# A change to a kernel

A Trainium2 kernel in raw Bass. Each change is traced through the code before it is run; then its result is given, and at the end why.

## The inputs

From the reference program:

~~~python
D_MODEL = 1024
BATCH = 1
SEQ = 512
DEPTH = 1
DEC_BATCH = 8
DEC_SEQ = 8
PAST_LEN = 2048
PAGE_SIZE = 128
A_GROUPS = ((128, 1), (512, 4), (2048, 16))
A_HEADS = 4
A_HEAD_DIM = 128
A_QKV = len(A_GROUPS) * A_HEADS * A_HEAD_DIM
A_OUT = A_HEADS * A_HEAD_DIM
Q_BLOCK = 128
R_HEADS = 4
R_KEY_DIM = 128
R_VAL_DIM = 256
R_QK = R_HEADS * R_KEY_DIM
R_V = R_HEADS * R_VAL_DIM
R_CHUNK = 128
ROPE_BASE = 10000.0
EPS = 1e-5
NEG_INF = -1e30
DEEPNORM_ALPHA = (2 * DEPTH) ** 0.25
DEEPNORM_BETA = (8 * DEPTH) ** -0.25
SPLIT_SIZES = (A_QKV, A_QKV, A_QKV, A_OUT, R_QK, R_QK, R_V, R_V, D_MODEL, D_MODEL)
D_IN = sum(SPLIT_SIZES)
SPLIT_POINTS = tuple(int(s) for s in np.cumsum(SPLIT_SIZES)[:-1])
kernel_name = 'dilated_retention_hybrid_step'
_drawn_inputs = setup_inputs
def setup_inputs(seed: int = 0) -> dict:
    key = jax.random.key(seed)
    ks = jax.random.split(key, 16)
    f32 = jnp.float32
    x_prompt = jax.random.normal(ks[0], (BATCH, SEQ, D_MODEL), f32)
    x_sample = jax.random.normal(ks[1], (DEC_BATCH, DEC_SEQ, D_MODEL), f32)
    caches = [jax.random.normal(ks[2 + g], (DEC_BATCH, min(w, PAST_LEN), 2, A_HEADS, A_HEAD_DIM), f32)
              for g, (w, _) in enumerate(A_GROUPS)]
    state_ret = 0.5 * jax.random.normal(ks[5], (DEC_BATCH, R_HEADS, R_KEY_DIM, R_VAL_DIM), f32)
    offs = np.concatenate([[0], np.cumsum(SPLIT_SIZES)])
    col_scale = np.ones((D_IN,), np.float32)
    col_scale[offs[2]:offs[3]] = DEEPNORM_BETA
    col_scale[offs[6]:offs[7]] = DEEPNORM_BETA
    w_in = jax.random.normal(ks[6], (D_MODEL, D_IN), f32) * (D_MODEL ** -0.5) * jnp.asarray(col_scale)
    w_pa = jax.random.normal(ks[7], (A_OUT, D_MODEL), f32) * (A_OUT ** -0.5) * DEEPNORM_BETA
    w_pb = jax.random.normal(ks[8], (R_V, D_MODEL), f32) * (R_V ** -0.5) * DEEPNORM_BETA
    w_o = jax.random.normal(ks[9], (D_MODEL, D_MODEL), f32) * (D_MODEL ** -0.5) * DEEPNORM_BETA
    gn_g = 1.0 + 0.02 * jax.random.normal(ks[10], (R_V,), f32)
    ln_g = 1.0 + 0.02 * jax.random.normal(ks[11], (D_MODEL,), f32)
    ln_b = 0.02 * jax.random.normal(ks[12], (D_MODEL,), f32)
    return {'x_prompt': x_prompt, 'x_sample': x_sample,
            'cache_kv_w128': caches[0], 'cache_kv_w512': caches[1], 'cache_kv_w2048': caches[2],
            'state_ret': state_ret,
            'w_in': w_in, 'w_pa': w_pa, 'w_pb': w_pb, 'w_o': w_o,
            'gn_g': gn_g, 'ln_g': ln_g, 'ln_b': ln_b}
def setup_inputs(seed=0):
    import zlib
    import numpy as np
    out = dict(_drawn_inputs(seed))
    spreads = {}
    factors = {}
    for name, (base, spread) in spreads.items():
        noise = np.random.default_rng([zlib.crc32(name.encode()), seed]).standard_normal(out[name].shape)
        drawn = base * np.exp(spread * noise) if base else spread * noise
        out[name] = jnp.asarray(drawn.astype(out[name].dtype))
    for name, factor in factors.items():
        out[name] = (out[name] * factor).astype(out[name].dtype)
    return out
~~~

## The kernel

This version passes the check below. Parts that the changes do not touch are left out, as marked.

~~~python
import math
from contextlib import ExitStack
import numpy as np
import concourse.bass as bass
from concourse import mybir
F32 = mybir.dt.float32
F32R = mybir.dt.float32r
ALU = mybir.AluOpType
ACT = mybir.ActivationFunctionType
AX = mybir.AxisListType
P = 128
D_MODEL, D_IN = 1024, 10240
KT_N = D_MODEL // P
SEQ, DEC_B, DEC_T = 512, 8, 8
NS = DEC_B * DEC_T
# ... lines 16 to 21 left out
G, H, DH = 3, 4, 128
RH, RK, RV = 4, 128, 256
A_QKV, A_OUT = G * H * DH, H * DH
# ... lines 25 to 32 left out
SCALE = DH ** -0.5
# ... lines 34 to 37 left out
CW = 256
HW = KT_N * CW // 2
A_CH, B_CH, C_CH = 6, 2, 2
UD, TD = 5, 6
C0_B = H * A_CH
C0_C = C0_B + RH * B_CH
C0_O = C0_C + KT_N * C_CH
ZR_UNIT = 23
A_UNITS = 27
B_UNITS = 10
A_TG, B_TG = 12, 10
U_B = H * A_UNITS
TG_B = TD + H * A_TG
TB_B = H * A_TG // 2
# ... lines 52 to 57 stand in the diff
OWN_AT, FAR_AT = 2 * P, 2 * P + OWN
COLS = FAR_AT + P
Q_VARIANTS = G + 4
SLOTS = ((0, 5), (5, 9), (9, 13))
KEY_BANK = (2, 3, 0, 2, 3)
FAR_Q = DEC_T // 2
FAR_PIECE = 8
FAR_PIECES = 64 // FAR_PIECE
ND_W = (384, 384, 256, 256)
ND_O = (0, 384, 768, 1024)
BLOCKS = ((2, 1, 1), (2, 1, 1), (3, 2, 2), (3, 2, 2))
PROB_GROUP = (4, 5, 6, 8)
# ... lines 70 to 77 left out
def shape_constants():
# ... lines 79 to 84 left out
    slope = 2.0 ** (-8.0 * np.arange(1, G * H + 1) / (G * H)).reshape(G, H)
    put("slopes", np.broadcast_to(slope.T.reshape(1, G * H), (P, G * H)))
    bias = np.zeros((H, QUAD, COLS))
    near, own, far = bias[:, :DEC_T, 0:OWN_AT].reshape(H, DEC_T, 2, P), np.zeros((H, DEC_T, G, DEC_T)), bias[:, :DEC_T, FAR_AT:]
    m = np.arange(P)
    t = np.arange(DEC_T)
    for q in range(DEC_T):
        idx = (m, 4 * m + q % 4, 16 * m + q)
        for g, (w, d) in enumerate(GROUPS):
# ... lines 94 to 100 left out
    bias[:, :DEC_T, 0:OWN_AT] = near.reshape(H, DEC_T, OWN_AT)
    bias[:, :DEC_T, OWN_AT:FAR_AT] = own.reshape(H, DEC_T, OWN)
# ... lines 103 to 109 left out
    pos[:, QBLK] = PAST + np.arange(P) % DEC_T
# ... lines 111 to 120 left out
    same = (j[None, :] // DEC_T == j[:, None] // DEC_T) & (ds >= 0)
# ... lines 122 to 124 left out
    for r in range(RH):
        kd[:, r, :QBLK] = (np.exp((P - 1.0 - i) * lg[r]) * ks)[:, None]
        kd[:, r, QBLK] = np.exp((DEC_T - 1.0 - i % DEC_T) * lg[r]) * ks
    put("kdec", kd)
    put("cdec", np.broadcast_to(np.stack([np.exp(P * lg), np.exp(DEC_T * lg)], 1), (P, RH, 2)))
    put("bmask", (i[:NS, None] // DEC_T == np.arange(DEC_B)[None]).astype(np.float32))
# ... lines 131 to 143 left out
STATE_AT = (0, 4, 2, 6)
# ... lines 145 to 151 left out
class Links:
    def __init__(self, eng, sem):
        self.eng, self.sem, self.base, self.n, self.turn, self.per = eng, sem, 0, 0, None, 0
    def enter(self, turn, per):
        self.base, self.turn, self.per, self.n = self.base + self.n, turn, per, 0
    def leave(self, turns):
        assert self.n == self.per, f"links per turn: {self.n}, not {self.per}"
        self.base, self.turn, self.n = self.base + turns * self.per, None, 0
    def after(self, ins):
# ... lines 161 to 163 left out
        self.eng.wait_ge(self.sem, v if self.turn is None else self.turn * self.per + v)
def bass_hybrid_step(nc, x_prompt, x_sample, cache128, cache512, cache2048, state_ret, w_in, w_pa, w_pb, w_o,
# ... lines 166 to 170 left out
    with ExitStack() as ctx:
        def sb(name, shape, dt=F32, scope=ctx):
            return scope.enter_context(nc.sbuf_tensor(name, shape, dt))
        def sem(name):
            return ctx.enter_context(nc.semaphore(name))
        bank = [ctx.enter_context(nc.psum_tensor(f"bank{b}", [P, 512], F32)) for b in range(8)]
# ... lines 177 to 196 left out
        qts = sb("qts", [P, H * G * NS], F32, scope_ab)
        ktn = sb("ktn", [P, H * G * NS], F32, scope_ab)
# ... lines 199 to 202 left out
        kv = sb("kv", [P, QBLK, 2 * G * DH], F32, scope_a)
        ks = sb("ks", [NS, G * DH], F32, scope_a)
        vn = sb("vn", [NS, G * DH], F32, scope_a)
        kt = sb("kt", [P, G, SEQ], F32, scope_a)
        qt = sb("qt", [P, G, SEQ], F32, scope_a)
        sp_ = [sb(f"scoresp{b}", [P, 7 * P], F32, scope_a) for b in range(2)]
        pt = [sb(f"pt{b}", [P, 7 * P], F32, scope_a) for b in range(2)]
        on = sb("on", [P, QBLK, DH], F32, scope_a)
        sg = sb("sg", [P, 2, HALF], F32, scope_a)
        nd = sb("nd", [P, sum(ND_W)], F32, scope_a)
        nmax = sb("nmax", [P, QBLK], F32, scope_a)
        rsum = sb("rsum", [P, QBLK], F32, scope_a)
        rinv = sb("rinv", [P, QBLK], F32, scope_a)
        far = sb("far", [P, 64, DH], F32, scope_a)
        qdup = sb("qdup", [P, P], F32, scope_a)
        qrow = sb("qrow", [P, DH], F32, scope_a)
        fsum = sb("fsum", [P, 64], F32, scope_a)
        fscr = nc.dram_tensor("fscr", (H, DEC_T, 2 * DEC_B, 64), F32, kind="Internal").ap()
# ... lines 221 to 226 stand in the diff
        kd = sb("kd", [P, TT, RK], F32, scope_b)
        vr = sb("vr", [P, TT, RV], F32, scope_b)
        qrt = qk[:, 0:2, :].rearrange("p t e -> p (t e)")
        qkts = qk[:, 2, 0:2 * NS]
        qdt = sb("qdt", [P, SEQ], F32, scope_b)
        krt = sb("krt", [P, SEQ], F32, scope_b)
        qdm = sb("qdm", [P, DEC_B * NS], F32, scope_b)
        atts = sb("atts", [NS, NS], F32, scope_b)
        st = raw[:, :].rearrange("p (b e) -> p b e", e=RV)
# ... lines 236 to 246 stand in the diff
        rstd = sb("rstd", [P, TT], F32, scope_b)
        half = sb("half", [P, TT], F32, scope_b)
        scope_b.close()
        scope_ab.close()
        ro = rot
        uh = sb("uh", [P, KT_N, NPAIR], F32R, scope_c)
        ul = sb("ul", [P, KT_N, NTOK], F32R, scope_c)
        ybh = sb("ybh", [P, 2 * RH, NTOK], F32R, scope_c)
        ybl = sb("ybl", [P, 2 * RH, NTOK], F32R, scope_c)
        oah = sb("oah", [P, H, NTOK], F32R, scope_c)
        oal = sb("oal", [P, H, NTOK], F32R, scope_c)
# ... lines 258 to 286 left out
        tg_done = sem("tg_done")
        tg_free = [sem(f"tg_free{b}") for b in range(2)]
        score_done = sem("score_done")
        score_free = sem("score_free")
        max_done = sem("max_done")
        exp_done = sem("exp_done")
        o_done = sem("o_done")
        o_read = sem("o_read")
        k_stored, v_stored = sem("k_stored"), sem("v_stored")
        kv_out = sem("kv_out")
        states_out = sem("states_out")
        chain_out = sem("chain_out")
# ... lines 299 to 304 stand in the diff
        far_out, far_free, far_back = sem("far_out"), sem("far_free"), sem("far_back")
        key_copied, key_used = sem("key_copied"), sem("key_used")
        v_used = [sem(f"v_used{s}") for s in range(3)]
        v_done = sem("v_done")
        qm_done = sem("qm_done")
        cs_done, rows_max, rows_exp = sem("cs_done"), sem("rows_max"), sem("rows_exp")
        rows_norm = sem("rows_norm")
        cp_done, cp_read = sem("cp_done"), sem("cp_read")
        co_copied = sem("co_copied")
        ct_done, co_read = sem("ct_done"), sem("co_read")
        rot_done, kd_done, km_done = sem("rot_done"), sem("kd_done"), sem("km_done")
# ... lines 316 to 329 left out
        CREDIT = [(w_low, 2), (unit_done, 5), (unit_free, 3), (gate_free, 2), (tg_done, 6), (score_free, 1),
                  (o_read, 1), (cs_done, 1), (key_used, 1), (v_done, 1), (co_read, 1), (kv_out, 1), (states_out, 1), (chain_out, 1), (far_summed, FAR_PIECES), (far_free, 1),
                  (gt_free, 4), (br_free, 4), (br_done, 1), (u_done, 1),
                  *((x, 1) for x in (*tg_free, *rt_free, *v_used))]
        block = ctx.enter_context(nc.Block())
        def settle(eng):
            eng.sem_inc(passed, 1)
        @block.sync
        def _(sp):
            def load_half(c, s, pieces):
                sp.wait_ge(w_low, c * 2 + s + 1)
                settle(sp)
                for dst, src in pieces:
                    sp.dma_start(dst, src).then_inc(w_in_s[s], 16 * (2 // len(pieces)))
            def columns(c, offs, width, which=(0, 1)):
                for s in which:
                    dst = wraw[s].rearrange("p (k n) -> p k n", n=CW)
                    src = w_in.rearrange("(k p) n -> p k n", p=P)[:, 4 * s:4 * s + 4, :]
                    if width == CW:
                        pieces = [(dst, src[:, :, bass.ds(offs[0], CW)])]
                    else:
                        pieces = [(dst[:, :, n * width:(n + 1) * width], src[:, :, bass.ds(offs[n], width)])
# ... lines 352 to 354 left out
            for s in range(2):
# ... lines 356 to 363 left out
                columns(0, (OFF_K, OFF_K + 512), DH, (s,))
            def rows(g, b, lo, n):
                w = GROUPS[g][0]
                src = caches[g][b].rearrange("s c h d -> s (c h d)")[DEC_T:w]
                dst = kv_s[g][b].rearrange("s c h d -> s (c h d)")[0:w - DEC_T]
                sp.dma_start(dst[bass.ds(lo, n), :], src[bass.ds(lo, n), :]).then_inc(copied, 16)
            def far_keys(h, half):
                if half == 0:
                    sp.wait_ge(far_summed, h * FAR_PIECES + FAR_PIECES)
                    settle(sp)
                src = caches[2].rearrange("b (n m q) c h e -> q (b n) m c (h e)", q=16, n=2)
                for q in range(half * FAR_Q, (half + 1) * FAR_Q):
                    sp.dma_start(far[q:P:DEC_T, :, :], src[q, :, :, 0, bass.ds(h * DH, DH)])\
                        .then_inc(far_in, 16)
            def stage_a(h, last, first=False):
                cols = [(OFF_K + 1024, OFF_V), (OFF_Q, OFF_Q + 512), (OFF_Q + 1024, OFF_ZA), (OFF_V + 512, OFF_V + 1024)]
                for j, (a, b) in enumerate(cols):
                    columns(h * A_CH + (j + 1), (h * DH + a, h * DH + b), DH)
                    if j == 0 and first:
                        sp.dma_start(con[:, P:NCONST], consts[:, P:NCONST]).then_inc(con_in, 16)
                    elif j == 0:
                        rows(2, 0, h * 510, 510)
                    elif j < 3:
                        far_keys(h, j - 1)
                    else:
                        rows(2, 1, h * 510, 510)
                columns(h * A_CH + 5, (h * RV + OFF_ZR,), CW)
                rows(2, 2, h * 510, 510)
                if first:
                    rows(2, 0, 0, 510)
                if last:
                    columns(C0_B, (OFF_QR, OFF_KR), RK)
                else:
                    columns(h * A_CH + 6, (h * DH + (DH + OFF_K), h * DH + (DH + OFF_K + 512)), DH)
                for b in range(D_COPY_B, A_COPY_B - 1):
                    rows(2, b, h * 510, 510)
                for b in range(A_COPY_B - 1):
                    rows(1, b, h * 126, 126)
                    rows(0, b, h * 30, 30)
# ... lines 403 to 410 left out
            def far_scores(r):
                src = fscr.rearrange("h q x m -> h q (x m)")
                for h in range(H):
                    sp.dma_start(fars[h * QUAD:h * QUAD + DEC_T, :], src[h, :, bass.ds(r * (2 * P), 2 * P)])\
                        .then_inc(far_back, 16)
            def retention_chunk(c, r, which):
                if which == 0:
                    columns(c, (r * RK + OFF_QR, r * RK + OFF_KR), RK)
                else:
                    columns(c, (r * RV + OFF_VR,), CW)
            views = [caches[g].rearrange("b (m d) c h e -> b m d c (h e)", d=GROUPS[g][1]) for g in range(G)]
            def load_tiles(b, which, slot):
# ... lines 423 to 437 stand in the diff
                    sp.wait_ge(v_used[slot], r * 2 + (x + 1))
                    load_tiles(r * 2 + x, 1, slot)
            def own_values(r, x):
                sp.wait_ge(v_done, r * 2 + (x + 1))
                for g in range(G):
                    w = GROUPS[g][0]
                    src = kv_s[g][bass.ds(r * 2 + x, 1), w - DEC_T:w, 1, :, :].rearrange("b t h d -> (b t) (h d)")
                    sp.dma_start(vown[g * DEC_T:(g + 1) * DEC_T, :], src).then_inc(vown_in, 16)
            def gate_chunk(c, f):
                columns(c, (f * P + OFF_GA, f * P + OFF_GB), P)
            def states(r):
                sp.wait_ge(w_low, r * (2 * B_CH) + (2 * C0_B + 6))
                sp.dma_start(st[:, :, :], state_ret[:, bass.ds(r, 1), :, :].rearrange("b r d e -> d (b r) e"))\
                    .then_inc(st_in, 16)
            retention_chunk(C0_B + 1, 0, 1)
            sp.wait_ge(a_end, 4)
            sp.wait_ge(far_free, H + 1)
# ... lines 455 to 481 stand in the diff
                    settle(sp)
                    head_constants(r + 1)
                    keys(r, 2)
# ... lines 485 to 490 stand in the diff
                stage_b(r, False)
            stage_b(RH - 1, True)
            def branch_chunk(c, f):
                pa = w_pa.rearrange("(k p) n -> p k n", p=P)[:, :, bass.ds(f * P, P)]
                pb = w_pb.rearrange("(k p) n -> p k n", p=P)[:, :, bass.ds(f * P, P)]
                d = [wraw[s][:, 0:6 * P].rearrange("p (k n) -> p k n", n=P) for s in range(2)]
                load_half(c, 0, [(d[0][:, 0:4, :], pa), (d[0][:, 4:6, :], pb[:, 0:2, :])])
                load_half(c, 1, [(d[1], pb[:, 2:8, :])])
            def out_chunk(c, n):
                src = w_o.rearrange("(k p) n -> p k n", p=P)
                for s in range(2):
                    dst = wraw[s][:, :].rearrange("p (k n) -> p k n", n=CW)
                    load_half(c, s, [(dst, src[:, 4 * s:4 * s + 4, n * CW:(n + 1) * CW])])
            def stage_c(f, last):
                branch_chunk(f * C_CH + (C0_C + 1), f)
                for b in range(A_COPY_B, DEC_B):
                    rows(2, b, f * 255, 255)
# ... lines 508 to 511 left out
                for b in range(A_COPY_B, DEC_B):
                    rows(1, b, f * 63, 63)
                    rows(0, b, f * 15, 15)
# ... lines 515 to 517 left out
            for n in range(1, 4):
                out_chunk(C0_O + n, n)
                if n == 1:
# ... lines 521 to 523 left out
                    for dst, src in ((lng, ln_g), (lnb, ln_b)):
                        sp.dma_start(dst[:, :], src.rearrange("(a d) -> a d", a=1).to_broadcast([P, D_MODEL]))\
                            .then_inc(ln_in, 16)
            sp.wait_ge(copied, 16 * (H * 3 * (A_COPY_B - 1) + RH * 4 + KT_N * 3 * (DEC_B - A_COPY_B)))
        @block.gpsimd
        def _(pool):
# ... lines 530 to 536 left out
            def store_kv(h, which):
                done = k_stored if which == 0 else v_stored
                for g in range(G):
                    w = GROUPS[g][0]
                    o = (which * G + g) * DH
                    if which == 0 or g == 0:
                        lo = QBLK - 1 if g == 0 else 0
                        dst = kv_p[g][0].rearrange("(t p) c h d -> p t c h d", p=P)[:, :, which, bass.ds(h, 1), :]
                        pool.dma_start(dst.rearrange("p t h d -> p t (h d)"), kv[:, lo:QBLK, o:o + DH]).then_inc(done, 16)
                    else:
                        for a in range(2):
                            dst = kv_p[g][0].rearrange("(j p a) c h d -> p j a c h d", p=P, a=2)[:, :, a, which, bass.ds(h, 1), :]
                            pool.dma_start(dst.rearrange("p j h d -> p j (h d)"), kv[:, 2 * a:2 * a + 2, o:o + DH]).then_inc(done, 16)
                    dst = kv_s[g][:, w - DEC_T:w, which, bass.ds(h, 1), :].rearrange("b t h d -> b t (h d)")
                    src = ks[:, g * DH:(g + 1) * DH] if which == 0 else vn[:, g * DH:(g + 1) * DH]
                    pool.dma_start(dst, src).then_inc(done, 16)
            with pool.Fori(0, H) as h:
# ... lines 554 to 556 left out
                for m in range(0, 64, FAR_PIECE):
# ... lines 558 to 560 left out
                    tt(a, a, qrow[:, :].rearrange("p (a e) -> p a e", a=1).to_broadcast([P, FAR_PIECE, DH]),
# ... lines 562 to 568 left out
                settle(pool)
# ... lines 570 to 586 left out
            def rotation(r):
                pool.wait_ge(unit_free, r * B_UNITS + (3 + U_B + 5))
                settle(pool)
# ... lines 590 to 598 left out
            def retention_head(r, last):
# ... lines 600 to 603 left out
                for n in range(4):
                    pool.wait_ge(rt_free[(5 + n) % 2], r * 9 + ((5 + n) // 2 + 2))
                    settle(pool)
                    at = STATE_AT[n]
                    dst = ret_s[at:at + 2, bass.ds(r, 1), :, :].rearrange("b r d e -> d (b r) e")
                    pool.dma_start(dst, st[:, at:at + 2, :]).then_inc(st_stored, 16)
# ... lines 610 to 612 left out
                settle(pool)
# ... lines 614 to 618 left out
                settle(pool)
                own.after(pool.tensor_scalar(rstd[:, 0:QBLK], bmv[:, 0:QBLK, 1], EPS, None, ALU.add))
                own.after(tt(rstd[:, 0:QBLK], rstd[:, 0:QBLK], half[:, 0:QBLK], ALU.pow))
                settle(pool)
# ... lines 623 to 637 left out
            for x, t in enumerate(FINISHED):
# ... lines 639 to 643 left out
        def _(pe):
            def turn(out, in_):
                k = in_.shape[0]
                return pe.transpose(out, in_, ident[0:k, 0:k])
# ... lines 648 to 653 left out
            def tok(t):
                return slice(NS + t * P, NS + (t + 1) * P)
# ... lines 656 to 659 left out
            def halves(hi, lo, s):
                return [(lambda k, a=a: a[:, k, s * HALF:(s + 1) * HALF]) for a in (hi, lo)]
            xh_all = xh[:, :, NS:NPAIR]
            def tiles(hi, lo, t):
                return [(lambda k, a=a: a[:, k, tok(t)]) for a in (hi, lo)]
            def rows_of(out, pair, lo, t, par, first=0, end=KT_N):
# ... lines 666 to 668 left out
                for k in range(KT_N):
                    for n, part in enumerate(w):
# ... lines 671 to 680 left out
            for n in range(WARM):
                turn(bank[7][:, 0:P], ident)
            for k, b in X_ORDER:
                if k in (0, KT_N // 2):
                    pe.wait_ge(x_in[k // (KT_N // 2)], 16)
                if k is None:
                    pe.wait_ge(x_in[2], 16)
                    for n in range(KT_N):
                        last = turn(bank[b][:, n * NS:(n + 1) * NS], xn[0:NS, QBLK, n * P:(n + 1) * P])
                else:
# ... lines 691 to 693 left out
                    for t in range(QBLK):
                        last = turn(bank[b][:, t * P:(t + 1) * P], xn[:, t, k * P:(k + 1) * P])
# ... lines 696 to 706 left out
            def attention_head(h, begun=0):
# ... lines 708 to 719 left out
                def scores(bi):
# ... lines 721 to 723 left out
                    for g in range(G):
# ... lines 725 to 729 left out
                def probs_by_key(bi, lo=0, hi=12):
# ... lines 731 to 733 left out
                    for x in range(lo, min(nb, hi)):
# ... lines 735 to 737 left out
                        last = turn(b[:, (x % 4) * P:(x % 4 + 1) * P], sp_[bi % 2][:, x * P:(x + 1) * P])
                        if x % 4 == 3 or x == nb - 1:
                            last.then_inc(tg_done, 1)
                def output(bi):
                    pe.wait_ge(o_read, h * QBLK + (bi + 1))
                    if bi == 0:
                        pe.wait_ge(far_row, h + 1)
                        settle(pe)
                    blocks = key_blocks(bi)
                    for x, (g, k) in enumerate(blocks):
                        if x % 4 == 0:
                            group_read(group_of(bi) + x // 4)
                        last = pe.matmul(bank[2][:, 0:P], pt[bi % 2][:, x * P:(x + 1) * P],
                                         kv[:, k, (G + g) * DH:(G + g + 1) * DH], start=(x == 0), stop=(x == len(blocks) - 1))
# ... lines 752 to 774 left out
                for g in range(2):
                    b = group_free(g)
                    for t in range(QBLK):
                        last = turn(b[:, t * P:(t + 1) * P], kv[:, t, g * DH:(g + 1) * DH])
                    last.then_inc(tg_done, 1)
# ... lines 780 to 782 left out
                for t in range(QBLK):
                    last = turn(b[:, t * P:(t + 1) * P], kv[:, t, 2 * DH:3 * DH])
                last.then_inc(tg_done, 1)
                b = group_free(3)
                settle(pe)
                for g in range(G):
                    last = turn(b[:, g * NS:(g + 1) * NS], ks[:, g * DH:(g + 1) * DH])
                last.then_inc(tg_done, 1)
                chunk_ready(h * A_CH + 3)
                for u in (14, 15, 16):
                    q2_za_unit(u)
                    if u == 15:
                        pe.wait_ge(unit_free, h * A_UNITS + (3 + 15))
                        pe.wait_ge(o_read, h * QBLK + 1)
                        turn(bank[2][:, P:2 * P], qdup[:, :]).then_inc(far_turned, 1)
# ... lines 798 to 825 left out
                for n in range(2):
                    pe.wait_ge(o_read, h * QBLK + (2 * n + 3))
                    b = group_free(10 + n)
                    for x in range(2):
                        last = turn(b[:, x * P:(x + 1) * P], on[:, 2 * n + x, :])
                    last.then_inc(tg_done, 1)
            attention_head(0, EARLY)
            with pe.Fori(1, H) as h:
                attention_head(h)
            def qk_unit(n, r, u):
                natural(0, r * B_UNITS + (n + U_B + u + 2), u, u % 2)
            chunk_ready(C0_B)
            qk_unit(0, 0, 0)
            for b in range(2):
                pe.wait_ge(tg_free[b], TB_B + 1)
            pe.matmul(bank[7][:, 0:1], ident, ident[:, 0:1], start=True, stop=True).then_inc(a_end, 1)
# ... lines 842 to 862 stand in the diff
                    natural(1, r * B_UNITS + (U_B + 5 + n + 2), t, (5 + n) % 2)
                def cached_scores(x):
                    def score_tile(j):
# ... lines 866 to 873 stand in the diff
                    for j in range(2, KTILES):
                        transpose_tile(r, x, j)
                    pe.wait_ge(qm_done, r * 2 + (x + 1))
                    settle(pe)
                    for j in range(KTILES):
# ... lines 879 to 887 stand in the diff
                    pe.wait_ge(co_read, r * 2 + (x + 1))
                    settle(pe)
                    pe.wait_ge(rows_norm, r * 2 + (x + 1))
                    settle(pe)
                    for n, o in enumerate((0, P, FAR_AT)):
                        turn(bank[5][:, n * P:(n + 1) * P], srow[:, o:o + P])
                    pe.matmul(bank[5][0:QUAD, 3 * P:4 * P], srow[:, OWN_AT:OWN_AT + QUAD], ident, start=True, stop=True)\
                        .then_inc(cp_done, 1)
                def cached_output(x):
                    pe.wait_ge(cp_read, r * 2 + (x + 1))
                    settle(pe)
                    for i in range(VTILES):
                        if i == TILES:
# ... lines 901 to 914 stand in the diff
                        elif i + 1 == SLOTS[s][1]:
                            last.then_inc(v_used[s], 1)
                def cached_turn(x):
                    pe.wait_ge(co_copied, r * 2 + (x + 1))
                    settle(pe)
                    turn(bank[5][:, 0:P], srow[:, 0:P]).then_inc(ct_done, 1)
                def group(n):
                    pe.wait_ge(rt_free[n % 2], r * 9 + (n // 2 + 1))
                    return bank[6 + n % 2]
                def group_read(n):
                    pe.wait_ge(rt_free[n % 2], r * 9 + (n // 2 + 2))
                def blocks(f, n=QBLK):
                    for t in range(n):
                        last = f(t, slice(t * P, (t + 1) * P))
                    last.then_inc(rt_done, 1)
                def sample_att():
                    b = group(2)
                    settle(pe)
                    pe.matmul(b[0:NS, 0:NS], qkts[:, NS:2 * NS], qkts[:, 0:NS], start=True, stop=True).then_inc(rt_done, 1)
                def sample_output():
# ... lines 935 to 938 left out
                    settle(pe)
# ... lines 940 to 947 left out
                def sample_state_pair(n):
                    out = [group(5 + n), group(6 + n)]
                    settle(pe)
                    for x in range(2):
                        for g in range(2):
                            o = (STATE_AT[n + g] + x) * RK
                            rows = slice(g * NS // 2, (g + 1) * NS // 2)
                            i = pe.matmul(out[g][:, x * RV:(x + 1) * RV], km[rows, o:o + RK], vr[rows, QBLK, :],
# ... lines 956 to 1002 left out
                settle(pe)
                turn(b[:, 0:NS], rot[0:NS, QBLK, 0:RK])
                turn(b[:, NS:2 * NS], rot[0:NS, QBLK, RK:2 * RK]).then_inc(rt_done, 1)
                b = group(1)
                blocks(lambda t, c: turn(b[:, c], rot[:, t, 0:RK]))
# ... lines 1008 to 1010 left out
                blocks(lambda t, c: turn(b[:, c], rot[:, t, RK:2 * RK]))
# ... lines 1012 to 1033 left out
                for e in range(2):
                    b = group(14 + e)
                    blocks(lambda t, c: turn(b[:, c], ro[:, t, e * P:(e + 1) * P]))
# ... lines 1037 to 1041 left out
                for e in range(2):
                    b = group(16 + e)
                    settle(pe)
                    turn(b[:, 0:NS], ro[0:NS, QBLK, e * P:(e + 1) * P]).then_inc(rt_done, 1)
# ... lines 1046 to 1061 left out
            def feature_tile(f, begun=0):
# ... lines 1063 to 1067 left out
                for u in range(4):
# ... lines 1069 to 1072 left out
                    hi, lo, k0, n = (oah, oal, 0, H) if u < 2 else (ybh, ybl, H, 2 * RH)
                    w = [(lambda k, a=a: a[1][:, (k + k0) // 6 * HW + (k + k0) % 6 * P:][:, 0:P]) for a in (wh, wl)]
                    mm3(bank[4 + u][:, 0:HALF], w, halves(hi, lo, u % 2), n).then_inc(br_done, 1)
# ... lines 1076 to 1087 left out
            for v, (n, t) in enumerate(OUT_UNITS):
# ... lines 1089 to 1095 left out
        def _(act):
# ... lines 1097 to 1105 left out
            for n, (k, b) in enumerate(X_ORDER):
# ... lines 1107 to 1115 left out
            def attention_head(h):
                def group(n, out, in_):
                    act.wait_ge(tg_done, h * A_TG + (TD + n + 1))
# ... lines 1119 to 1132 left out
                def next_high(j):
                    at = (-4, 0, 5, 10, 14, 18)[(j + 1) % 6]
                    more = 27 if j == 5 else 0
                    high(h * A_CH + (j + 1), (j + 1) % 2,
                         lambda: act.wait_ge(unit_done, h * A_UNITS + (UD + at + more)))
# ... lines 1138 to 1157 left out
                sigmoid(24, 3)
                probs(3, 8)
                sigmoid(25, 4)
                sigmoid(26, 5)
            with act.Fori(0, H) as h:
                attention_head(h)
            act.sem_inc(a_end, 1)
            def at(a, o, *dims):
                a = a[:, o:o + 1]
                return bass.AP(tensor=a.tensor, offset=a.offset, ap=[a.ap[0], *[list(d) for d in dims]])
            def queries(r, x):
                act.wait_ge(cs_done, r * 2 + (x + 1))
# ... lines 1170 to 1179 stand in the diff
                               k[:, :, :, b, :].rearrange("p g h b t -> p g h (b t)"), ACT.Copy).then_inc(qm_done, 1)
            def key_tiles(r, x, first, end):
                for j in range(first, end):
                    if j == 0:
                        act.wait_ge(key_used, r * 2 + (x + 1))
                        settle(act)
                    act.wait_ge(tg_done, r * B_TG + (TG_B + KTILES * x + j + 1))
                    act.activation(keyt[j][:, :], bank[KEY_BANK[j]][:, :], ACT.Copy).then_inc(key_copied, 1)
            def retention_head(r, last):
                def used_b(n):
                    return lambda: act.wait_ge(unit_done, r * B_UNITS + (UD + U_B + n))
                def rows(x):
                    act.wait_ge(rows_max, r * 2 + (x + 1))
                    act.activation(srow[:, :], srow[:, :], ACT.Exp, bias=smx[:, 0:1], accum_out=smx[:, 1:2])\
                        .then_inc(rows_exp, 1)
                def cached_output(x):
                    act.wait_ge(v_done, r * 2 + (x + 2))
                    act.activation(srow[:, 0:P], bank[4][:, 0:DH], ACT.Copy).then_inc(co_copied, 1)
# ... lines 1198 to 1200 left out
                key_tiles(r, 0, 2, KTILES)
                rows(0)
# ... lines 1203 to 1207 left out
                key_tiles(r, 1, 0, KTILES)
# ... lines 1209 to 1212 left out
                rows(1)
# ... lines 1214 to 1257 left out
            for x, t in enumerate(FINISHED):
                m = P if t < QBLK else NS
                act.wait_ge(y_done, x + 1)
                dst = y_prompt[0, t * P:(t + 1) * P, :] if t < QBLK else y_sample.rearrange("b t d -> (b t) d")
                act.dma_start(dst, z[0:m, t, :]).then_inc(y_stored, 16)
            act.wait_ge(y_stored, 16 * TT)
        @block.vector
        def _(dve):
# ... lines 1266 to 1273 left out
            for n, (k, b) in enumerate(X_ORDER):
# ... lines 1275 to 1285 left out
            def attention_head(h):
# ... lines 1287 to 1289 left out
                def group(n):
                    dve.wait_ge(tg_done, h * A_TG + (TD + n + 1))
                    return bank[6 + n % 2]
                def queries(u, g, s):
                    b = unit(u)
                    if s == 0:
                        dve.tensor_scalar(qts[:, bass.ds(h * (G * NS) + g * NS, NS)], b[:, 0:NS], SCALE, None, ALU.mult)
                        if g == 2:
                            for n in range(2):
                                dve.tensor_scalar(qdup[:, :].rearrange("p (b n q) -> p b n q", q=DEC_T, n=2)[:, :, n, :],
                                                  b[:, 0:NS].rearrange("p (b q) -> p b q", q=DEC_T), SCALE, None, ALU.mult)
# ... lines 1301 to 1314 left out
                def keys_values(u, t, lo):
# ... lines 1316 to 1319 left out
                    nk = max(0, min(CW, G * DH - lo))
# ... lines 1321 to 1323 left out
                    if nk < CW:
                        parts.append((vn[:, lo + nk - G * DH:lo + CW - G * DH], nk, CW))
# ... lines 1326 to 1331 left out
                def softmax(bi):
# ... lines 1333 to 1336 left out
                    dve.wait_ge(tg_done, h * A_TG + (TD + (-4, -2, 5, 6)[bi]))
                    o = 0
                    for g in range(G):
# ... lines 1340 to 1342 left out
                        i = dve.scalar_tensor_tensor(
                            out=sp_[bi % 2][:, o:o + n], in0=nd[:, end - n:end],
                            scalar=const("slopes")[:, bass.ds(h * G + g, 1)], in1=bank[3 + g][:, 0:n],
# ... lines 1346 to 1377 left out
                dve.tensor_copy(ktn[:, bass.ds(h * (G * NS), G * NS)], b[:, 0:G * NS]).then_inc(tg_free[1], 1)
# ... lines 1379 to 1387 left out
                def far_sum(n):
                    dve.wait_ge(far_prod, h * FAR_PIECES + (n + 1))
                    if n == 0:
                        dve.wait_ge(far_free, h + 1)
                        settle(dve)
# ... lines 1393 to 1425 left out
                zr(3)
                for n in range(2):
                    b = group(10 + n)
                    o = oa[:, bass.ds(h * NTOK + (NS + 2 * n * P), 2 * P)].rearrange("p (j a) -> p j a", a=2)
                    tt(o, b[:, 0:2 * P].rearrange("p (a j) -> p j a", a=2), o, ALU.mult).then_inc(tg_free[n % 2], 1)
            with dve.Fori(0, H) as h:
                own.enter(h, 7)
                attention_head(h)
            own.leave(H)
            dve.wait_ge(tg_free[1], TB_B + 1)
            dve.sem_inc(a_end, 1)
# ... lines 1437 to 1442 stand in the diff
                b = bank[t % 2]
                if t < QBLK:
                    dve.tensor_copy(qk[:, t, :], b[:, 0:2 * RK]).then_inc(unit_free, 1)
                    return
                own.after(dve.tensor_copy(qk[0:NS, t, :], b[0:NS, 0:2 * RK]))
                tt(qk[0:NS, t, :], b[NS:P, 0:2 * RK], qk[0:NS, t, :], ALU.add).then_inc(unit_free, 1)
            projected(0, 0, 0)
            low(C0_B + 1, 1)
            for t in range(1, TT):
                projected(0, 0, t)
            oav = oa[:, :].rearrange("p (h n) -> p h n", n=NTOK)
            def retention_head(r, last):
# ... lines 1455 to 1457 left out
                def at(a, o, *dims):
                    a = a[:, o:o + 1]
                    return bass.AP(tensor=a.tensor, offset=a.offset, ap=[a.ap[0], *[list(d) for d in dims]])
                def rows(x):
                    dve.wait_ge(cs_done, r * 2 + (x + 2))
                    settle(dve)
                    tt(srow[:, 0:FAR_AT], bank[4][:, 0:FAR_AT], const("bias")[:, 0:FAR_AT], ALU.add)
                    if x == 0:
                        dve.wait_ge(far_back, r * (16 * H) + 16 * H)
                        settle(dve)
                    own.after(tt(srow[:, FAR_AT:COLS], fars[:, x * P:(x + 1) * P], const("bias")[:, FAR_AT:COLS], ALU.add))
                    dve.tensor_reduce(smx[:, 0:1], srow[:, :], AX.X, ALU.max, negate=True).then_inc(rows_max, 1)
# ... lines 1470 to 1479 stand in the diff
                    dve.tensor_scalar(srow[:, :], srow[:, :], smx[:, 2:3], None, ALU.mult).then_inc(rows_norm, 1)
                def output(x):
                    dve.wait_ge(ct_done, r * 2 + (x + 1))
                    o = oav[:, :, bass.ds(r * 16 + 8 * x, DEC_T)]
                    tt(o, at(bank[5], 0, (QUAD, H), (1, DEC_T)), o, ALU.mult).then_inc(co_read, 1)
                def values(n, ahead=0):
                    dve.wait_ge(unit_done, r * B_UNITS + (UD + U_B + 5 + n + ahead + 1))
                    b = bank[(5 + n) % 2]
                    t = (QBLK, 0, 1, 2, 3)[n]
                    if t < QBLK:
                        dve.tensor_copy(vr[:, t, :], b[:, 0:RV]).then_inc(unit_free, 1)
# ... lines 1491 to 1499 left out
                def statistics():
                    dve.wait_ge(rt_free[0], r * 9 + 8)
                    settle(dve)
                    dve.wait_ge(rt_free[1], r * 9 + 8)
                    settle(dve)
# ... lines 1505 to 1508 left out
                    settle(dve)
# ... lines 1510 to 1552 left out
                rows(0)
# ... lines 1554 to 1560 left out
                diag = bass.AP(tensor=diag.tensor, offset=diag.offset, ap=[diag.ap[0], [NS + DEC_T, DEC_B], [1, DEC_T]])
                tt(diag, b[:, 0:NS].rearrange("p (b q) -> p b q", q=DEC_T),
                   hcon[:, P:P + DEC_T].rearrange("p (a n) -> p a n", a=1).to_broadcast([P, DEC_B, DEC_T]), ALU.mult)\
# ... lines 1564 to 1584 left out
                rows(1)
# ... lines 1586 to 1622 left out
            for n, (lo, src, hi) in enumerate(halves):
                dve.wait_ge(split_h, n + 1)
                tt(lo.rearrange("p k n -> p (k n)"), src, hi.rearrange("p k n -> p (k n)").bitcast(F32), ALU.subtract)\
                    .then_inc(split_l, 1)
            def feature_tile(f, first=False):
# ... lines 1628 to 1630 left out
                for u in range(4):
# ... lines 1632 to 1634 left out
                    s = slice((u % 2) * HALF, (u % 2 + 1) * HALF)
# ... lines 1636 to 1664 left out
            for v, (n, t) in enumerate(OUT_UNITS):
# ... lines 1666 to 1690 left out
_OUTS = ([(1, SEQ, D_MODEL), (DEC_B, DEC_T, D_MODEL)] + [(1, min(w, SEQ), 2, H, DH) for w, _ in GROUPS]
         + [(1, RH, RK, RV)] + [(DEC_B, w, 2, H, DH) for w, _ in GROUPS] + [(DEC_B, RH, RK, RV)])
def kernel(**inputs):
# ... lines 1694 to 1704 left out
    for i, shape in enumerate(_OUTS):
# ... lines 1706 to 1709 left out
~~~

## The check

Each version is built for the chip and then run in the instruction-level simulator with its race detector on. The run must end, and the outputs must be finite and agree with the reference within bounds. A version can fail by a data race, a semaphore race, a deadlock, NaN or inf, wrong values, a read of memory that it has not written, or a refusal by the build. The simulator fills memory that was never written with NaN and refuses most reads of bytes that still belong to an earlier tile.

## Change 1, to the kernel above

~~~diff
--- before.py
+++ after.py
@@ -52,6 +52,7 @@
 A_COPY_B = 5
 D_COPY_B = A_COPY_B - 2
 QUAD = P // H
+TURNED = H * DEC_T
 KTILES, TILES = 5, 13
 VTILES = TILES + 1
 OWN = G * DEC_T
@@ -221,6 +222,7 @@
         scope_a.close()
         scope_b = ExitStack()
         cslot = [sb(f"cslot{s}", [P, n, H * DH], F32, scope_b) for s, n in enumerate((5, 4, 4))]
+        keyslot = sb("keyslot", [P, KTILES, H * DH], F32, scope_b)
         keyt = [sb(f"keyt{j}", [P, H * P], F32, scope_b) for j in range(KTILES)]
         qk = sb("qk", [P, TT, 2 * RK], F32, scope_b)
         rot = sb("rot", [P, TT, 2 * RK], F32, scope_b)
@@ -236,11 +238,11 @@
         schain = sb("schain", [P, QBLK, RV], F32, scope_b)
         fars = sb("fars", [P, 2 * P], F32, scope_b)
         km = sb("km", [NS, DEC_B * RK], F32, scope_b)
-        qm = sb("qm", [P, Q_VARIANTS * P], F32, scope_b)
+        qm = sb("qm", [P, Q_VARIANTS * TURNED], F32, scope_b)
         kown = sb("kown", [P, G * H * DEC_T], F32, scope_b)
         srow = sb("srow", [P, COLS], F32, scope_b)
         smx = sb("smx", [P, 4], F32, scope_b)
-        pm = sb("pm", [P, VTILES * P], F32, scope_b)
+        pm = sb("pm", [P, VTILES * TURNED], F32, scope_b)
         vown = sb("vown", [P, H * DH], F32, scope_b)
         bst = sb("bst", [P, TT, 6], F32, scope_b)
         bmv = sb("bmv", [P, TT, 2], F32, scope_b)
@@ -299,6 +301,7 @@
         cleared = sem("cleared")
         a_end, b_end = sem("a_end"), sem("b_end")
         slot_in = [sem(f"slot_in{s}") for s in range(3)]
+        key_in = sem("key_in")
         vown_in = sem("vown_in")
         far_in = sem("far_in")
         far_turned, far_row, far_prod, far_summed = sem("far_turned"), sem("far_row"), sem("far_prod"), sem("far_summed")
@@ -423,15 +426,16 @@
                 def pick(g, lo, k):
                     return views[g][bass.ds(b, 1), :, lo:lo + k, which, :].rearrange("b m d e -> m (b d) e")
                 if slot == 0:
-                    sp.dma_start(cslot[slot][:, 0:1, :], pick(0, 0, 1)).then_inc(slot_in[slot], 16)
-                    sp.dma_start(cslot[slot][:, 1:5, :], pick(1, 0, 4)).then_inc(slot_in[slot], 16)
+                    dst, landed = (keyslot, key_in) if which == 0 else (cslot[slot], slot_in[slot])
+                    sp.dma_start(dst[:, 0:1, :], pick(0, 0, 1)).then_inc(landed, 16)
+                    sp.dma_start(dst[:, 1:5, :], pick(1, 0, 4)).then_inc(landed, 16)
                 else:
                     sp.dma_start(cslot[slot][:, 0:4, :], pick(2, SLOTS[slot][0] - 5, 4)).then_inc(slot_in[slot], 32)
             def keys(r, x):
-                sp.wait_ge(v_used[0], r * 2 + (x + 1))
+                sp.wait_ge(tg_done, r * B_TG + (TG_B + KTILES * x))
                 load_tiles(r * 2 + x, 0, 0)
             def near_values(r, x):
-                sp.wait_ge(tg_done, r * B_TG + (TG_B + KTILES * x + KTILES))
+                sp.wait_ge(v_used[0], r * 2 + (x + 1))
                 load_tiles(r * 2 + x, 1, 0)
             def far_values(r, x):
                 for slot in (1, 2):
@@ -455,27 +459,27 @@
             sp.wait_ge(kd_done, 1)
             keys(0, 0)
             far_scores(0)
+            states(0)
+            near_values(0, 0)
             far_values(0, 0)
-            states(0)
             def stage_b(r, last):
-                near_values(r, 0)
+                keys(r, 1)
                 settle(sp)
                 own_values(r, 0)
                 rows(2, A_COPY_B - 1, r * 510, 255)
-                keys(r, 1)
+                rows(2, A_COPY_B - 1, r * 510 + 255, 255)
+                rows(1, A_COPY_B - 1, r * 126, 126)
                 sp.wait_ge(states_out, r + 2)
                 if last:
                     gate_chunk(C0_C, 0)
                 else:
                     settle(sp)
                     retention_chunk(r * B_CH + (C0_B + 2), r + 1, 0)
+                near_values(r, 1)
                 far_values(r, 1)
-                near_values(r, 1)
                 if not last:
                     retention_chunk(r * B_CH + (C0_B + 3), r + 1, 1)
                 own_values(r, 1)
-                rows(2, A_COPY_B - 1, r * 510 + 255, 255)
-                rows(1, A_COPY_B - 1, r * 126, 126)
                 rows(0, A_COPY_B - 1, r * 30, 30)
                 if not last:
                     sp.wait_ge(rt_free[1], r * 9 + 6)
@@ -485,6 +489,7 @@
                     sp.wait_ge(rows_max, r * 2 + 2)
                     settle(sp)
                     far_scores(r + 1)
+                    near_values(r, 2)
                     far_values(r, 2)
                     states(r + 1)
             with sp.Fori(0, RH - 1) as r:
@@ -842,21 +847,18 @@
             for u in range(1, TT):
                 qk_unit(0, 0, u)
             def transpose_tile(r, x, j):
-                for n, (lo, hi) in enumerate(SLOTS):
-                    if j == lo:
-                        pe.wait_ge(slot_in[n], r * 128 + (64 * x + 32))
-                        settle(pe)
-                    if lo <= j < hi:
-                        s, k = n, j - lo
+                if j == 0:
+                    pe.wait_ge(key_in, r * 64 + (32 * x + 32))
+                    settle(pe)
                 if j == 2:
                     pe.wait_ge(unit_free, r * B_UNITS + (3 + U_B + 5 + 4 * x))
                 if j > 2:
                     pe.wait_ge(key_copied, r * (2 * KTILES) + (KTILES * x + j - 2))
                 for h in range(H):
-                    last = turn(bank[KEY_BANK[j]][:, h * P:(h + 1) * P], cslot[s][:, k, h * DH:(h + 1) * DH])
+                    last = turn(bank[KEY_BANK[j]][:, h * P:(h + 1) * P], keyslot[:, j, h * DH:(h + 1) * DH])
                 last.then_inc(tg_done, 1)
             def quad(h):
-                return slice(h * QUAD, (h + 1) * QUAD)
+                return slice(h * QUAD, h * QUAD + DEC_T)
             def retention_head(r, last_head):
                 def value_unit(n):
                     t = (QBLK, 0, 1, 2, 3)[n]
@@ -866,8 +868,8 @@
                         pe.wait_ge(key_copied, r * (2 * KTILES) + (KTILES * x + j + 1))
                         g, variant = (0, 0) if j == 0 else (1, G + j - 1)
                         for h in range(H):
-                            o = variant * P + h * QUAD
-                            last = pe.matmul(bank[4][quad(h), g * P:(g + 1) * P], qm[:, o:o + QUAD],
+                            o = variant * TURNED + h * DEC_T
+                            last = pe.matmul(bank[4][quad(h), g * P:(g + 1) * P], qm[:, o:o + DEC_T],
                                              keyt[j][:, h * P:(h + 1) * P], start=(j < 2), stop=(j in (0, KTILES - 1)))
                         if j == KTILES - 1:
                             last.then_inc(key_used, 1)
@@ -879,9 +881,9 @@
                         score_tile(j)
                     for g in range(G):
                         for h in range(H):
-                            o, n = g * P + h * QUAD, (g * H + h) * DEC_T
+                            o, n = g * TURNED + h * DEC_T, (g * H + h) * DEC_T
                             at = OWN_AT + g * DEC_T
-                            last = pe.matmul(bank[4][quad(h), at:at + DEC_T], qm[:, o:o + QUAD], kown[:, n:n + DEC_T],
+                            last = pe.matmul(bank[4][quad(h), at:at + DEC_T], qm[:, o:o + DEC_T], kown[:, n:n + DEC_T],
                                              start=True, stop=True)
                     last.then_inc(cs_done, 1)
                 def cached_probs(x):
@@ -901,14 +903,14 @@
                             pe.wait_ge(vown_in, r * (2 * 16 * G) + 16 * G * (x + 1))
                         for n, (lo, hi) in enumerate(SLOTS):
                             if i == lo:
-                                pe.wait_ge(slot_in[n], r * 128 + (64 * x + 64) if n == 0 else r * 64 + (32 * x + 32))
+                                pe.wait_ge(slot_in[n], r * 64 + (32 * x + 32))
                                 settle(pe)
                             if lo <= i < hi:
                                 s, k = n, i - lo
                         v = vown[:, :] if i == TILES else cslot[s][:, k, :]
                         for h in range(H):
-                            o = i * P + h * QUAD
-                            last = pe.matmul(bank[4][quad(h), 0:DH], pm[:, o:o + QUAD], v[:, h * DH:(h + 1) * DH],
+                            o = i * TURNED + h * DEC_T
+                            last = pe.matmul(bank[4][quad(h), 0:DH], pm[:, o:o + DEC_T], v[:, h * DH:(h + 1) * DH],
                                              start=(i == 0), stop=(i == TILES))
                         if i == TILES:
                             last.then_inc(v_done, 1)
@@ -1170,10 +1172,10 @@
                 settle(act)
                 b = bass.ds(r * 2 + x, 1)
                 q = qts[:, :].rearrange("p (h g b q) -> p g h b q", g=G, b=DEC_B, q=DEC_T)
-                act.activation(at(qm, 0, (P, G), (QUAD, H), (1, DEC_T)), q[:, :, :, b, :].rearrange("p g h b q -> p g h (b q)"),
+                act.activation(at(qm, 0, (TURNED, G), (DEC_T, H), (1, DEC_T)), q[:, :, :, b, :].rearrange("p g h b q -> p g h (b q)"),
                                ACT.Copy)
                 q = qts[:, :].rearrange("p (h g b e j) -> p g j h b e", g=G, b=DEC_B, e=2, j=4)
-                act.activation(at(qm, G * P, (P + 1, 4), (QUAD, H), (4, 2)),
+                act.activation(at(qm, G * TURNED, (TURNED + 1, 4), (DEC_T, H), (4, 2)),
                                q[:, 1, :, :, b, :].rearrange("p j h b e -> p j h (b e)"), ACT.Copy)
                 k = ktn[:, :].rearrange("p (h g b t) -> p g h b t", g=G, b=DEC_B, t=DEC_T)
                 act.activation(kown[:, :].rearrange("p (g h t) -> p g h t", g=G, h=H),
@@ -1437,6 +1439,7 @@
             dve.wait_ge(a_end, 4)
             dve.wait_ge(gn_in, 16)
             dve.memset(qm[:, :], 0.0)
+            dve.memset(bank[4][:, :], 0.0)
             dve.memset(pm[:, :], 0.0).then_inc(cleared, 1)
             def projected(n, r, t):
                 dve.wait_ge(unit_done, r * B_UNITS + (n + UD + U_B + t + 1))
@@ -1470,10 +1473,13 @@
                 def probs(x):
                     dve.wait_ge(cp_done, r * 2 + (x + 1))
                     settle(dve)
-                    dve.tensor_copy(pm[:, 0:P], bank[5][:, 0:P])
-                    dve.tensor_copy(at(pm, P, (P + 1, 4), (QUAD, H), (4, 2)), at(bank[5], P, (1, 4), (QUAD, H), (4, 2)))
-                    dve.tensor_copy(at(pm, 5 * P, (P + 1, DEC_T), (QUAD, H)), at(bank[5], 2 * P, (1, DEC_T), (QUAD, H)))
-                    dve.tensor_copy(pm[0:OWN, TILES * P:], bank[5][0:OWN, 3 * P:]).then_inc(cp_read, 1)
+                    dve.tensor_copy(at(pm, 0, (DEC_T, H), (1, DEC_T)), at(bank[5], 0, (QUAD, H), (1, DEC_T)))
+                    dve.tensor_copy(at(pm, TURNED, (TURNED + 1, 4), (DEC_T, H), (4, 2)),
+                                    at(bank[5], P, (1, 4), (QUAD, H), (4, 2)))
+                    dve.tensor_copy(at(pm, 5 * TURNED, (TURNED + 1, DEC_T), (DEC_T, H)),
+                                    at(bank[5], 2 * P, (1, DEC_T), (QUAD, H)))
+                    dve.tensor_copy(at(pm[0:OWN, :], TILES * TURNED, (DEC_T, H), (1, DEC_T)),
+                                    at(bank[5][0:OWN, :], 3 * P, (QUAD, H), (1, DEC_T))).then_inc(cp_read, 1)
                 def normalise_rows(x):
                     dve.wait_ge(rows_exp, r * 2 + (x + 1))
                     own.after(dve.reciprocal(smx[:, 2:3], smx[:, 1:2]))
~~~

### Trace

1. Hunks in order.
- `TURNED = 32`.
- `keyslot` is added: 5×512 fp32, 10,240 B per partition.
- `qm` shrinks from 7×128 to 7×32 columns, `pm` from 14×128 to 14×32.
- `key_in` is a new semaphore.
- `load_tiles` sends slot-0 keys to `keyslot`/`key_in` and values to `cslot[0]`/`slot_in[0]`.
- `keys` and `near_values` exchange their waits (`tg_done`, `v_used[0]`).
- The SP order of `keys`, `near_values`, `far_values`, `states` and `rows` moves.
- `transpose_tile` reads `keyslot` after `key_in`.
- `quad(h)` becomes 8 partitions.
- Score, own and value matmuls take 8-column stationaries; `slot_in` counts change.
- `queries` and `probs` get new strides.
- DVE clears `bank[4]`.

2. Space. `keyslot` adds 10,240 B. `qm` gives back 7×96×4 = 2,688 B and `pm` 14×96×4 = 5,376 B. Net growth is 2,176 B per partition in `scope_b`. Many allocations of the outer scope are left out, so the total cannot be formed; a small risk stays.

3. Query layout. The first activation writes column g·32 + h·8 + t. The second starts at 96 with dims (33,4),(8,4),(4,2), giving 96 + 32j + h·8 + (j+4e). `score_tile` reads `variant * TURNED + h * DEC_T`: j=0 uses variant 0, and j=1..4 use variants 3..6. Variant 3+j' therefore holds only queries j' and j'+4, with zeros elsewhere from `memset(qm)`. The last element is 96 + 99 + 24 + 4 = 223, the end of 224 columns. Own scores read g·32 + h·8, the plain variants. These agree.

4. Probability layout. `bank[5]` holds transposed rows, with column h·32 + t per block. Tile 0 goes to h·8 + t. Tile 1+j gets column h·8 + j + 4e from (33,4),(8,4),(4,2). Tile 5+q gets 160 + 33q + 8h, so column h·8 + q. The own tile lands at 416 + h·8 + t on partitions 0..23, from 3P + h·32 + t. The last column is 447 of 448. `cached_output` reads `i * TURNED + h * DEC_T`, which matches. Slicing `pm[0:OWN, :]` before `at` keeps a 24-partition first dim on both sides. Rows 24..127 of the own tile stay zero from `memset(pm)`. All are VectorE copies from one PSUM input in fp32, with three free dims.

5. Narrow outputs. Each matmul now writes partitions 32h..32h+7, while `rows` reads `bank[4][:, 0:FAR_AT]` on all 128 and ACT reads `bank[4][:, 0:DH]`. Do partitions 8..31 of a quadrant hold anything defined? Previously zero stationary columns filled them. Now `dve.memset(bank[4][:, :], 0.0)` fills the whole bank once. The Trainium skill's PSUM page says `first_mm` clears bits and not data, and that inactive partitions of a written quadrant keep their data though their bit is set. No printed stage-B matmul later names those partitions: units use banks 0/1, key turns 2, 3, 0, row turns 5, groups 6/7. So the zeros last through every r and x. Padding scores are 0 plus the zero bias, and the padding output is 0, as before.

6. Is that memset ordered? DVE first waits `a_end` 4, after stage A, where bank 4 carried scores that DVE itself read. PE's work around `a_end` touches banks 0, 1 and 7. Bank 4's next writer is `score_tile`, behind `qm_done`, which ACT raises after writing `qm`. ACT's wait on `cleared` is in a left-out line, but `cleared` rides on the memset of `pm`, which follows the one of `bank[4]` in the strict FIFO of VectorE. The placement puts the new clear under the existing signal.

7. Accumulation. j=0 has start and stop; j=1 starts group 1 in columns 128..255 and clears bits only, leaving group 0's data. Tiles 2..4 then add. Own matmuls start separate columns after that. Values run from start at i=0 to stop at 13. Eight output columns at partitions 0/32/64/96 keep the column-tile starts legal.

8. Key handshake. `key_in` rises 32 per load; PE waits 64r + 32x + 32: 32, 64, 96, up to 256. `keys` waits `tg_done` at 10r + 54 + 5x. Stage A ends at 6 credit + 48 = 54, so `keys(0,0)` passes. `keys(0,1)` waits 59, all five transposes of x=0. `keys(0,2)` waits 64, and the next head's `keys(1,1)` waits 69. PE attaches the increment to the last turn of each tile, so the overwritten bytes have been read. Can increments of a later load meet an earlier wait? The later load is issued only after PE passed the earlier one.

9. Value handshake. `slot_in[0]` now gets 2×16 per x, slots 1 and 2 one DMA of 32: one formula, 64r + 32x + 32, fits all. `near_values` waits `v_used[0]` ≥ 2r + x + 1: 1 by credit, then 2 after tile 4 of x=0, then 3. The last head loads x=1 only. Counts agree, and `cslot[0]` is overwritten only after its matmuls.

10. Could the SP order block? In the prologue `states(0)` waits `w_low` 54, produced by the low halves of chunk 25, already requested; that path is projections, not values. Then near and far values pass on credit. In `stage_b`, `keys(r,1)` needs x=0's turns, fed by the loaded keys. `near_values(r,1)` needs `cached_output(0)`, whose keys, near, far and own values were all issued earlier. Previously that same `v_used` value was awaited even before `states_out`, so PE reaches it without the later chunks. Scores for x=1 have their keys already. At the loop end, `keys(r,2)` needs x=1's turns, `far_scores` needs `rows_max`, and `near_values(r,2)` needs `cached_output(1)`, whose loads are all ahead. No cycle shows.

11. Lost ordering. `keys(r,2)` no longer waits for values. What followed it? `far_scores` has `rows_max`, `far_values` has its own `v_used`, `states` has `w_low`, `own_values` has `v_done`. Each buffer keeps its own guard. `keyslot` first lands after `a_end`, `far_free` and `kd_done`, so stage-A users of those bytes are finished. The moved `rows` calls remain four per r, matching `RH * 4`, on disjoint DRAM rows.

12. PSUM reuse in `transpose_tile`: j<2 has no bank wait, but the preceding `score_tile` calls wait `key_copied` for all five tiles, so banks 2 and 3 were drained. PE order is unchanged.

13. Weighing: no fault follows from the printed lines. The riskiest access is the full-partition read of `bank[4]` over narrow writes, closed by `dve.memset(bank[4][:, :], 0.0)` ahead of `cleared`. The remaining doubt is SBUF space and the left-out waits. The forecast is a pass.

Verdict before the run: it passes the check (chance of passing: 82 in 100).

### Result

The version passed the check. It also gave the right result on a Trainium2 chip.

## Why change 1 passed

A near version deadlocked:

~~~text
DeadlockException: Deadlock detected!
simulate(): machine quiescent with 5 timeline(s) still parked — deadlock:
  The program has branches, so an instruction said to be still to come may never run.
  Core 0: SP is stuck at I-7069 (UnconditionalBranch, just after kernel.py:346): copied (Sem198) is 2112 and must be >= 2176. Everything found on this core that adds to it has run; SP I-1055 (DMACopy, kernel.py:372) is the last in program order.
  Core 0: PE is stuck at I-7077 (EventSemaphore, just after kernel.py:656): barrier_Pool_Activation_PE_DVE_SP_release (Sem97) is 0 and must be >= 1. PL I-7084 (EventSemaphore) would add 4, but comes 1 instruction after I-7083, where PL is stuck.
[cut]
~~~

From that version to this one:

~~~diff
--- before.py
+++ after.py
@@ -467,5 +467,6 @@
                 settle(sp)
                 own_values(r, 0)
-                rows(2, A_COPY_B - 1, r * 510, 510)
+                rows(2, A_COPY_B - 1, r * 510, 255)
+                rows(2, A_COPY_B - 1, r * 510 + 255, 255)
                 rows(1, A_COPY_B - 1, r * 126, 126)
                 sp.wait_ge(states_out, r + 2)
~~~

The change moves the `rows` calls inside `stage_b`, and SP's last instruction counts them: `sp.wait_ge(copied, 16 * (H * 3 * (A_COPY_B - 1) + RH * 4 + KT_N * 3 * (DEC_B - A_COPY_B)))`. That is 16 × (48 + 16 + 72) = 2176. Each `rows` call adds 16 however many rows it copies, so `RH * 4` demands exactly four calls per retention head.

This version has four: two `rows(2, A_COPY_B - 1, …, 255)`, one `rows(1, …, 126)` and one `rows(0, …, 30)`.

The near version merged the two 255-row copies into one of 510. The bytes were the same, but each of the four heads had one increment fewer: 4 × 16 = 64, and 2176 − 64 = 2112. The message gives exactly that: `copied (Sem198) is 2112 and must be >= 2176`, with everything that adds to it already run. SP never passes its last wait. The message shows PE waiting on a barrier release that Pool never reaches, likely the end-of-block barrier held up by SP. The rule comes from the code's count, and the message confirms it.

The full-partition reads of `bank[4]` over 8-partition outputs are kept defined by `dve.memset(bank[4][:, :], 0.0)`; its removal was not run.

The trace in hindsight. The deciding step is 11: "four per r, matching `RH * 4`", recounted as 16 × 136 = 2176. Steps 8 and 9 recount correctly (54, 59, 64, 69; 32 to 256; 1, 2, 3).

Step 4 is false in "All are VectorE copies … with three free dims": only the copy to `pm` at `TURNED` has three, and the other three have two.

Step 5 is false in "the padding output is 0, as before". The old `dve.tensor_copy(pm[:, 0:P], bank[5][:, 0:P])` also copied the padding columns, whose probabilities are exponentials of the padding scores and not 0, so the old padding output was not 0. This does no harm, because `output` reads only the first `DEC_T` columns of each quadrant.

Step 6 rested on a left-out wait for `cleared`. Step 12 rested on left-out call sites, and no `score_tile` precedes the first `transpose_tile`. The pass settles that the 2,176 B of growth in step 2 fits, and that no left-out wait blocks the run.

To carry over. When DMA calls that each raise a shared semaphore are moved, split or merged, recount the calls against the final wait; copying the same bytes with fewer calls, each still adding 16, leaves the count short.
